# A change to a kernel

A Trainium2 kernel in raw Bass. Each change is traced through the code before it is run; then its result is given, and at the end why.

## The inputs

From the reference program:

~~~python
D_MODEL = 1024
BATCH = 1
SEQ = 512
DEPTH = 2
GRID_W = 64
CTX_LEN = 256
HEAD_DIM = 64
BRANCH_W = 256
N_BRANCH = 4
A_Q_HEADS = 4
A_KV_HEADS = 2
D_Q_HEADS = 4
D_KV_HEADS = 2
FNET_GROUPS = 4
SGU_GROUPS = 4
GROUP_W = 64
CHUNK = 128
Q_BLOCK = 128
WINDOW = 128
ROPE_BASE = 10000.0
EPS = 1e-6
KV_W = 128
IN_SIZES = (BRANCH_W, KV_W, KV_W, BRANCH_W,
            BRANCH_W, KV_W, KV_W, BRANCH_W,
            BRANCH_W, BRANCH_W,
            BRANCH_W, BRANCH_W, BRANCH_W)
IN_W = 9 * BRANCH_W + 4 * KV_W
CHUNK_2 = 64
ROPE_THETA = 10000.0
NORM_EPS = 1e-6
F32 = jnp.float32
SSM_HEAD_DIM = 64
SSM_HEADS = D_MODEL // SSM_HEAD_DIM
SSM_INNER = SSM_HEADS * SSM_HEAD_DIM
SSM_STATE = 128
SSM_GROUPS = 2
CONV_WIDTH = 4
SSM_CONV_CH = SSM_INNER + 2 * SSM_GROUPS * SSM_STATE
DIFF_HEAD_DIM = 64
DIFF_HEADS = D_MODEL // (2 * DIFF_HEAD_DIM)
DIFF_WIDTH = DIFF_HEADS * 2 * DIFF_HEAD_DIM
EVEN_SIZES = (SSM_INNER, SSM_CONV_CH, SSM_HEADS, DIFF_WIDTH, DIFF_WIDTH, DIFF_WIDTH)
def setup_inputs(seed=0):
    out = dict(first_inputs(seed))
    for name, value in second_inputs(seed + 1).items():
        if name != "x":
            out[name + "_2"] = value
    return out
def setup_inputs(seed=0):
    import zlib
    import numpy as np
    out = dict(_drawn_inputs(seed))
    spreads = {}
    factors = {'ctx': 3.239,
     'norm_w': 6.703,
     'qn_a': 8.0,
     'kn_a': 8.0,
     'qn_d': 8.0,
     'kn_d': 8.0,
     'sink_d': 8.0,
     'b_sp': 8.0,
     'b_merge': 8.0,
     'norm_mix_2': 20.873,
     'ev_conv_b_2': 58.688,
     'ev_d_skip_2': 200.0,
     'ev_gate_norm_2': 64.0,
     'ev_subln_2': 64.0,
     'od_lam_re_2': 64.0,
     'od_lam_im_2': 37.272,
     'od_log_step_2': 42.32,
     'od_b_re_2': 54.544,
     'od_b_im_2': 54.12,
     'od_c_re_2': 53.008,
     'od_c_im_2': 54.224,
     'od_d_skip_2': 64.0,
     'od_b_glu_2': 200.0,
     'od_q_norm_2': 200.0,
     'od_kv_norm_2': 200.0,
     'norm_ffn_2': 34.674,
     'norm_final_2': 186.497,
     'ev_lambdas_2': 3.704}
    for name, (base, spread) in spreads.items():
        noise = np.random.default_rng([zlib.crc32(name.encode()), seed]).standard_normal(out[name].shape)
        drawn = base * np.exp(spread * noise) if base else spread * noise
        out[name] = jnp.asarray(drawn.astype(out[name].dtype))
    for name, factor in factors.items():
        out[name] = (out[name] * factor).astype(out[name].dtype)
    return out
~~~

## The kernel

This version passes the check below. Parts that the changes do not touch are left out, as marked.

~~~python
import concourse.bass as bass
from concourse import mybir
from contextlib import ExitStack
import numpy as np
F32 = mybir.dt.float32
I32 = mybir.dt.int32
F32R = mybir.dt.float32r
ACT = mybir.ActivationFunctionType
ALU = mybir.AluOpType
AX = mybir.AxisListType
P = 128
D = 1024
KD = D // P
SEQ = 512
CTX = 256
TOK = SEQ + CTX
XT_TILES = SEQ // P
TILES = TOK // P
DEPTH = 2
PANEL = 256
EPS = 1e-6
NEG = -3.0e38
BANK = 512
# ... lines 24 to 42 left out
        self.at, self.n = {}, 0
# ... lines 44 to 61 left out
def win_jobs(l):
    tiles = TILES if l == 0 else XT_TILES
    jobs = []
    for panel, kind in enumerate(WIN_KINDS):
        if kind in ("q", "z", "u"):
            jobs += [(panel, kind, m, "dve" if kind == "q" else "act") for m in range(2)]
        elif kind == "kv":
            jobs += [(panel, "k", 0, "dve")]
            jobs += [(panel, "vt", t, "dve") for t in range(TILES)]
        else:
            jobs += [(panel, kind, t, "dve" if kind == "f" else "act") for t in range(tiles)]
# ... lines 73 to 81 stand in the diff
    for _h, _k in enumerate(HALVES):
        GEMMS += [(f"up{_n}{_h}", [2] * _k), (f"down{_n}{_h}", [1] * KD)]
    if _n == 0:
        GEMMS += [("od_in", [2, 2, 2, 2, 2]), ("od_low", [4, 4, 12]), ("glu", [4]), ("od_out", [2] * 4)]
WHOLE = ("ada", "od_in", "od_low", "glu", "od_out")
PANEL0, JOB0, DONE, SPLITS, IS_SPLIT = {}, {}, [], [], []
for _name, _counts in GEMMS:
# ... lines 89 to 95 stand in the diff
           "mix1", "odin", "s5w", "s5s", "s5o", "nq", "nkv", "odlow", "mla", "glu", "odout", "ffn1", "up10", "down10", "up11",
           "down11", "final"]
ENDED = {name: n + 1 for n, name in enumerate(STAGES)}
NORMS = [("l0", 8), ("l1", 8), ("mix0", 8), ("gate", 8), ("ffn0", 8), ("mix1", 8), ("q", 3), ("kv", 2),
         ("ffn1", 8), ("final", 8)]
NORM0 = {n: sum(k for _, k in NORMS[:i]) for i, (n, _) in enumerate(NORMS)}
NORMI = {n: i for i, (n, _) in enumerate(NORMS)}
def attention_units(l):
    units = [(b, t, h) for b in range(2) for t in range(XT_TILES) for h in range(4)]
    if l == 0:
        units += [(b, t, h) for b in range(2) for t in range(XT_TILES, TILES) for h in range(4)]
# ... lines 107 to 116 left out
def build(nc, xt, ctxt, cvec, pack1, pack_c, w_fnet, w_ada, w_in, w_br, w_merge, w_out,
          pos, pack2, s5_bc, ev_w_in, ev_w_out, od_w_in, w_glu, w_uq, w_ukv, od_w_out, ffn_gate, ffn_up, ffn_down, out):
    ctx = ExitStack()
    with ctx:
        def sem(name):
            return ctx.enter_context(nc.semaphore(name))
        psum = ctx.enter_context(nc.psum_tensor("psum", [P, 8 * BANK], F32))
        where, placed = [0], [0]
# ... lines 125 to 137 left out
        def take(*shape, at=None):
            if at is None:
                at = where[0]
                where[0] += -(-int(np.prod(shape)) // 16) * 16
            return place(at, shape, F32)
# ... lines 143 to 149 left out
        brs = take(KD, PANEL)
        brs_at = where[0] - KD * PANEL
        sil = take(KD, 2)
        ada = take(DEPTH, 3, KD, 2)
# ... lines 154 to 156 left out
        h_at = where[0]
        h_parts = parts(KD, TOK, at=(h_at, h_at + KD * TOK))
        mrg_parts = parts(KD, TOK, at=(h_at, h_at + KD * TOK))
        where[0] = h_at + 2 * KD * TOK
        gate = take(4, 2, TOK)
        gate_at = where[0] - 8 * TOK
        mrg_at = where[0]
        qk = take(6, TOK)
        vv = take(2, TILES, P)
        mrg = take(KD, TOK, at=mrg_at)
        U = take(2, TOK, at=brs_at)
        otok = take(2, 2 * P, at=brs_at + 2 * TOK)
        gs = take(2, TOK, at=where[0])
# ... lines 170 to 175 stand in the diff
            ap = pk1[:, a:a + n]
            if len(shape) > 1:
# ... lines 178 to 183 left out
        ada_first = [take(KD, PANEL, at=h_at + n * 2048) for n in range(6)] + [take(KD, PANEL, at=gate_at + n * 2048) for n in range(2)]
        sq1, rs1, ts1 = take(2, TOK, at=mrg_at), take(TOK, at=mrg_at + 2 * TOK), take(2, TOK, at=mrg_at + 3 * TOK)
        q_sq, q_rs, t1 = take(3, TOK, at=w_at), take(3 * TOK, at=w_at + 3 * TOK), take(3, TOK, at=w_at + 6 * TOK)
        cs_x, cs_c = take(XT_TILES, 2, SEQ, at=w_at), take(2, 2 * CTX, at=w_at + 7168)
# ... lines 188 to 264 left out
        NORM_AT = {name: (sq1, rs1, ts1) if name in ("l0", "l1") else (sq3, rs3, None) if name in ("q", "kv") else (sq2, rs2, ts2)
                   for name, _ in NORMS}
        u_dram = nc.dram_tensor("u_steps", (SEQ, SEQ), F32, kind="Internal").ap()
        ident, ones = c1("ident"), c1("ones")
        ident2, ones2 = c2("ident"), c2("ones")
        c_loaded = sem("c_loaded")
        x_loaded = sem("x_loaded")
# ... lines 272 to 282 stand in the diff
        mrg_high, mrg_split = sem("mrg_high"), sem("mrg_split")
        act_order, dve_order = sem("act_order"), sem("dve_order")
        silu_ready = sem("silu_ready")
# ... lines 286 to 288 left out
        win_free = {"act": sem("win_free_act"), "dve": sem("win_free_dve")}
# ... lines 290 to 404 left out
        def panel(q):
            return q % 2, 16 * (q // 2 + 1)
        def slot_view(s, k, n):
            return ring[:, s, 0:k * n].rearrange("p (k n) -> p k n", k=k)
        def split_view(q, k, n):
            s = (SPLITS[q] - 1) % 2
            return [w[:, s, 0:k * n].rearrange("p (k n) -> p k n", k=k) for w in w_parts]
# ... lines 412 to 420 stand in the diff
                q0 = PANEL0[stage]
                per = DONE[q0 + 1] - (DONE[q0 - 1] if q0 else 0)
                for s in range(2):
                    free(q0 + s)
                    sp.dma_start(slot_view((q0 + s) % 2, k, n), src(0, s)).then_inc(panel_loaded[(q0 + s) % 2], 16)
                with sp.Fori(1, iters) as i:
                    for s in range(2):
                        if IS_SPLIT[q0]:
                            sp.wait_ge(panel_split, i * 2 + (SPLITS[q0 + s] - 2))
                        else:
                            sp.wait_ge(gemm_done, i * per + (DONE[q0 + s] - per))
                        sp.dma_start(slot_view((q0 + s) % 2, k, n), src(i, s)).then_inc(panel_loaded[(q0 + s) % 2], 16)
            def load_panel(q, dst, src):
                free(q)
                sp.dma_start(dst, src).then_inc(panel_loaded[q % 2], 16)
            def cols_of(w):
                v = w.rearrange("(k p) n -> p k n", p=P)
                return lambda i, s: v[:, :, bass.ds(i * 2 * PANEL + s * PANEL, PANEL)]
            sp.dma_start(xT[:, :, 0:SEQ], xt).then_inc(x_loaded, 16)
            sp.dma_start(xT[:, :, SEQ:TOK], ctxt).then_inc(x_loaded, 16)
# ... lines 441 to 447 stand in the diff
                    for g in range(2):
# ... lines 449 to 478 stand in the diff
                        else:
                            sp.wait_ge(panel_split, i * 4 + (SPLITS[q0 + r] - 2))
                        sp.dma_start(slot_view(s, KD, PANEL), mg_v[:, :, bass.ds(i * PANEL + r * D, PANEL)])\
                            .then_inc(panel_loaded[s], 16)
                merge_turn(0, True)
                with sp.Fori(1, 4) as i:
                    merge_turn(i, False)
                stream(f"wout{l}", cols_of(w_out[l]), KD, PANEL, 2)
            def cols2(w, k0=0):
                v = w.rearrange("(k p) n -> p k n", p=P)
                return lambda i, s: v[:, :, bass.ds(i * 2 * PANEL + s * PANEL, PANEL)]
            after(sp, "merge1")
            sp.dma_start(pk2, pack2).then_inc(pack2_loaded, 16)
            ev_v = ev_w_in[0].rearrange("(k p) n -> p k n", p=P)
            stream("ev_zx", lambda i, s: ev_v[:, :, bass.ds(i * 2 * PANEL + s * PANEL, PANEL)], KD, PANEL, 5)
# ... lines 494 to 526 left out
            sp.wait_ge(final_ready, 8)
            sp.dma_start(out, hT).then_inc(out_stored, 16)
            sp.wait_ge(out_stored, 16)
        @block.tensor
        def _(pe):
            mm = nc.tensor.matmul
            ones_now = [ones]
            def ready(q):
                s, n = panel(q)
                pe.wait_ge(panel_loaded[s], n)
                return s
            def turn_ready(q, i):
                s, n = panel(q)
                pe.wait_ge(panel_loaded[s], i * 16 + n)
                return s
            def split_ready(q, k=KD, n=PANEL, i=None):
                pe.wait_ge(panel_split, SPLITS[q] if i is None else i + SPLITS[q])
                return split_view(q, k, n)
# ... lines 545 to 559 left out
            def ada_job(p, w):
                for m in range(2):
                    o = 7 * BANK + 64 + 4 * p + 2 * m
# ... lines 563 to 568 stand in the diff
                before = {e: sum(1 for j in win_jobs(0) if j[3] == e) if l else 0 for e in freed}
# ... lines 570 to 581 stand in the diff
                        last = product(psum[:, b:b + SEQ], weights, lambda part, k: h_parts[part][:, k, 0:SEQ])
                        if l == 0 or kind == "k":
# ... lines 584 to 587 left out
            def qk_norm(l):
                for b in range(2):
# ... lines 590 to 593 left out
                    for t in range(3):
                        if l == 0 or t == 2:
                            last = mm(psum[:, 3 * BANK + t * CTX:3 * BANK + (t + 1) * CTX], c1("block_ones"),
# ... lines 597 to 603 left out
            def attention(l):
                units = attention_units(l)
                base = UNITS0[l]
                def scores(u):
                    b, t, h = units[u]
                    first, n_x, _ = unit_keys(b, t)
# ... lines 610 to 635 left out
                def mix(u):
                    b, t, h = units[u]
                    blocks = unit_keys(b, t)[2]
# ... lines 639 to 647 stand in the diff
                                  vv[:, b, blk, 64 * (h // 2):64 * (h // 2) + 64], start=j == 0, stop=j == len(blocks) - 1)
                    last.then_inc(mixed, 1)
# ... lines 650 to 658 left out
            def fourier(l):
                for pr in range(2):
                    for c, m in enumerate(("cos_c", "nsin_c")):
                        last = mm(psum[:, 7 * BANK + (2 * pr + c) * P:7 * BANK + (2 * pr + c + 1) * P], c1(m), wf[:, l, pr, :],
                                  start=True, stop=True)
                last.then_inc(fnet_w, 1)
                pe.wait_ge(cs_loaded, 16 + 32 * l)
                for pr in range(2):
                    for c in range(2):
                        o = (2 * pr + c) * BANK
                        for t in range(XT_TILES):
                            last = mm(psum[:, o:o + BANK], bf[:, t, pr * P:(pr + 1) * P], cs_x[:, t, c, :],
                                      start=t == 0, stop=t == XT_TILES - 1)
                    if l == 0:
                        pe.wait_ge(cs_loaded, 32)
                        for t in range(2):
                            last = mm(psum[:, (4 + pr) * BANK:(5 + pr) * BANK], bf[:, XT_TILES + t, pr * P:(pr + 1) * P],
                                      cs_c[:, t, :], start=t == 0, stop=t == 1)
                    last.then_inc(dft_time, 1)
                pe.wait_ge(fnet_w_copied, l + 1)
                for pr in range(2):
# ... lines 680 to 683 left out
                    if l == 0:
                        for c in range(2):
                            last = mm(psum[:, o + BANK:o + BANK + CTX], wfc[:, pr, c, :], ff[:, pr, c, SEQ:TOK],
                                      start=c == 0, stop=c == 1)
                    last.then_inc(dft_done, 1)
            def spatial(l):
                for pr in range(2):
                    for m in range(TILES if l == 0 else XT_TILES):
# ... lines 692 to 697 left out
            def merge(l):
                q0 = PANEL0[f"merge{l}"]
                width = TOK if l == 0 else SEQ
                def turn(i, first):
                    for r in range(4):
                        w = split_ready(q0 + r, i=i * 4)
                        for m in range(2):
                            n = 2 * r + m
                            if n >= 2 or not first:
                                pe.wait_ge(merge_used, i * 8 + (32 * l + n - 1))
                            o = m * 4 * BANK
                            weights = lambda part, k: w[part][:, k, m * P:(m + 1) * P]
# ... lines 710 to 717 stand in the diff
                                if l == 0:
                                    last = mm(psum[:, o + 3 * BANK:o + 3 * BANK + CTX], lw, gate[:, r, k, SEQ:TOK],
# ... lines 720 to 724 left out
            def wout(l):
                q0 = PANEL0[f"wout{l}"]
                def turn(i, first):
                    for s in range(2):
                        w = split_ready(q0 + s, i=i * 2)
                        for m in range(2):
# ... lines 731 to 733 left out
                            elif n == 0:
# ... lines 735 to 744 left out
            pe.wait_ge(pack_loaded, 16 * 9)
            for l in range(DEPTH):
# ... lines 747 to 756 stand in the diff
                qk_norm(l)
                stage_end("pe", pe)
# ... lines 759 to 764 left out
                merge(l)
# ... lines 766 to 1105 left out
        def _(act):
# ... lines 1107 to 1109 left out
            f(sil, sil, ACT.Silu).then_inc(silu_ready, 1)
            act.wait_ge(x_loaded, 32)
# ... lines 1112 to 1121 left out
            def shift(l):
                for k in range(KD):
                    act.wait_ge(scaled, KD * l + k + 1)
                    for a, (lo, hi) in enumerate(((0, SEQ), (SEQ, TOK))):
                        last = f(h_parts[0][:, k, lo:hi], ts1[:, k % 2, lo:hi], ACT.Identity, bias=ada[:, l, 0, k, a:a + 1])
# ... lines 1127 to 1130 left out
                    f(mrg_parts[0][:, k, 0:width], mrg[:, k, 0:width], ACT.Copy).then_inc(mrg_high, 1)
            def win(l):
# ... lines 1133 to 1139 stand in the diff
                        br = {2: 0, 5: 1, 7: 2, 10: 3}[p]
                        last = f(gate[:, br, m, 0:width], psum[:, b:b + width], ACT.Silu)
                    elif kind == "u":
# ... lines 1143 to 1145 left out
                    last.then_inc(win_free["act"], 1)
# ... lines 1147 to 1206 left out
            def merge(l):
                width = TOK if l == 0 else SEQ
                bm = c1("b_merge", DEPTH, 4, KD)
                def turn(i, first):
                    for r in range(4):
                        for m in range(2):
                            n = 2 * r + m
                            act.wait_ge(gemm_done, i * 8 + (JOB0[f"merge{l}"] + n + 1))
# ... lines 1215 to 1217 left out
                            f(gs[:, m, 0:width], psum[:, o:o + width], ACT.Sigmoid,
                              bias=bm[:, l, r, bass.ds(i * 2 + m, 1)]).then_inc(gate_sig, 1)
# ... lines 1220 to 1240 left out
            def ev_zx():
                for n in range(8):
                    act.wait_ge(gemm_done, JOB0["ev_zx"] + n + 1)
# ... lines 1244 to 1286 left out
            def ev_qkv():
# ... lines 1288 to 1291 left out
                for n in range(16):
                    act.wait_ge(gemm_done, JOB0["ev_qk"] + n + 1)
# ... lines 1294 to 1296 left out
                for n in range(16):
                    act.wait_ge(gemm_done, JOB0["ev_v"] + n + 1)
# ... lines 1299 to 1342 left out
            def ffn_up_(n, h):
                base = KF * n + h * HALVES[0]
                def turn(i, first):
                    for m in range(2):
                        act.wait_ge(gemm_done, i * 4 + (JOB0[f"up{n}{h}"] + m + 1))
# ... lines 1348 to 1350 left out
                    for m in range(2):
                        act.wait_ge(hid_raw, i * 2 + (base + m + 1))
                        f(hid_parts[0][:, bass.ds(i * 2 + m, 1), :].rearrange("p o n -> p (o n)"), th[:, m, :], ACT.Copy).then_inc(hid_high, 1)
# ... lines 1354 to 1361 left out
            def od_in():
# ... lines 1363 to 1372 left out
                for n in range(10):
                    act.wait_ge(gemm_done, JOB0["od_in"] + n + 1)
# ... lines 1375 to 1401 left out
            def od_low():
                for h in range(MLAH):
                    act.wait_ge(gemm_done, JOB0["od_low"] + h + 1)
                    f(qm[0:96, h, :], psum[0:96, (h % 4) * BANK:(h % 4 + 1) * BANK], ACT.Copy).then_inc(qm_raw, 1)
                for n in range(12):
                    act.wait_ge(gemm_done, JOB0["od_low"] + 8 + n + 1)
# ... lines 1408 to 1412 left out
            def glu():
                for m in range(4):
                    act.wait_ge(gemm_done, JOB0["glu"] + m + 1)
# ... lines 1416 to 1426 left out
        @block.vector
# ... lines 1428 to 1438 stand in the diff
                                             op0=ALU.add, op1=ALU.mult))
            def norm(name, width, dim):
# ... lines 1441 to 1446 stand in the diff
                order(v.reciprocal(rs[:, 0:width], rs[:, 0:width]))
# ... lines 1448 to 1454 stand in the diff
                    for a, (lo, hi) in enumerate(((0, SEQ), (SEQ, TOK))):
                        last = v.scalar_tensor_tensor(out=h_parts[1][:, k, lo:hi], in0=ts1[:, k % 2, lo:hi], scalar=ada[:, l, 0, k, a:a + 1],
                                                      in1=h_parts[0][:, k, lo:hi].bitcast(F32), op0=ALU.add, op1=ALU.subtract)
                    return last
                for k in range(KD + 1):
                    if k < KD:
                        for a, (lo, hi) in enumerate(((0, SEQ), (SEQ, TOK))):
# ... lines 1462 to 1467 left out
            def split_merged(l):
                width = TOK if l == 0 else SEQ
                for k in range(KD):
                    dve.wait_ge(mrg_high, KD * l + k + 1)
# ... lines 1472 to 1481 stand in the diff
                    if kind in ("q", "k"):
                        t = 3 * br + (m if kind == "q" else 2)
                        last = v.tensor_copy(qk[:, t, 0:width], psum[:, b:b + width])
                    elif kind == "vt":
                        last = v.tensor_copy(vv[:, br, m, :], psum[:, b + P:b + PANEL])
# ... lines 1487 to 1492 stand in the diff
                rc = q_rs[:, 3 * SEQ:3 * TOK].rearrange("p (t n) -> p t n", t=3)
                t_x = t1[:, 0:3, 0:SEQ]
                for b in range(2):
                    n = 2 * l + b
                    dve.wait_ge(qk_summed, n + 1)
                    lo = 0 if l == 0 else 2 * CTX
                    v.tensor_scalar(q_rs[:, 0:3 * SEQ], psum[:, 0:3 * SEQ], 1.0 / 64, EPS, ALU.mult, ALU.add)
                    v.tensor_scalar(q_rs[:, 3 * SEQ + lo:3 * TOK], psum[:, 3 * SEQ + lo:3 * TOK], 1.0 / 64, EPS,
                                    ALU.mult, ALU.add).then_inc(qk_var, 1)
# ... lines 1502 to 1518 left out
            def attention(l):
                units = attention_units(l)
                base = UNITS0[l]
                def maxes(u):
                    b, t, h = units[u]
                    first, n_x, blocks = unit_keys(b, t)
# ... lines 1525 to 1555 left out
                for u in range(len(units) + 2):
# ... lines 1557 to 1560 left out
                    if u >= 2:
                        outputs(u - 2)
# ... lines 1563 to 1572 stand in the diff
                    dve.wait_ge(dft_done, 2 * l + pr + 1)
                    g = gate[:, 2, pr, 0:width]
                    v.tensor_tensor(g, psum[:, 2 * pr * BANK:2 * pr * BANK + width], g, ALU.mult)
            def spatial(l):
                tiles = TILES if l == 0 else XT_TILES
                for pr in range(2):
# ... lines 1579 to 1582 left out
                    order(v.tensor_tensor(w.rearrange("p (m c) -> p m c", m=tiles),
                                          psum[:, o:o + tiles * P].rearrange("p (m c) -> p m c", m=tiles), b, ALU.add))
# ... lines 1585 to 1587 left out
            def merge(l):
                width = TOK if l == 0 else SEQ
                def turn(i):
                    for r in range(4):
                        for m in range(2):
# ... lines 1593 to 1595 left out
                            acc = mrg[:, bass.ds(i * 2 + m, 1), 0:width].rearrange("p o n -> p (o n)")
                            if r == 0:
                                v.tensor_tensor(acc, gs[:, m, 0:width], y, ALU.mult).then_inc(merge_used, 1)
                            else:
# ... lines 1600 to 1603 left out
                                v.tensor_tensor(acc, acc, tmp[:, m, 0:width], ALU.add).then_inc(merge_added, 1)
                with dve.Fori(0, 4) as i:
                    turn(i)
            def wout(l):
                with dve.Fori(0, 2) as i:
                    for n in range(4):
                        dve.wait_ge(gemm_done, i * 4 + (JOB0[f"wout{l}"] + n + 1))
# ... lines 1611 to 1668 left out
            def ev_zx():
                taps = c2("conv_w", 12, 4)
                for n in range(12):
                    b = ((8 + n) % 6) * BANK
                    dve.wait_ge(gemm_done, JOB0["ev_zx"] + 8 + n + 1)
# ... lines 1674 to 1715 left out
            def ssd_heads():
                tri = c2("tri").unsqueeze(1).broadcast_to([P, NCH, P])
                ch = lambda a: a.rearrange("p (c t) -> p c t", c=NCH)
                def mask(h):
# ... lines 1720 to 1722 left out
                    v.tensor_tensor(ch(tm[:, h % 2, :]), ch(bcs[:, h % 2, :]), tri, ALU.add).then_inc(masked, 1)
# ... lines 1724 to 1742 left out
            def ev_qkv():
                l4 = c2("lambdas", 2, 2, 64)
                order(v.tensor_tensor(lam_products, l4[:, :, 0, :], l4[:, :, 1, :], ALU.mult))
                v.tensor_reduce(lamw[:, 0:2], lam_products, AX.X, ALU.add).then_inc(lam_dot, 1)
# ... lines 1747 to 1752 left out
                for n in range(16):
# ... lines 1754 to 1757 left out
                    v.tensor_tensor(qk2[:, n, :], qk2[:, n, :], swp, ALU.add).then_inc(roped, 1)
# ... lines 1759 to 1803 left out
            def subln():
                r = vd.rearrange("p c n -> p (c n)")
                order(v.tensor_scalar(cols[:, 16:17], c2("subln"), 1.0 - LAM_INIT, None, ALU.mult))
                for h in range(8):
                    dve.wait_ge(sub_summed, h + 1)
                    v.tensor_scalar(r[:, h * SEQ:(h + 1) * SEQ], psum[:, h * BANK:(h + 1) * BANK], 1.0 / P, EPS, ALU.mult, ALU.add).then_inc(sub_var, 1)
# ... lines 1810 to 1819 left out
                for n in range(KD):
                    dve.wait_ge(gemm_done, JOB0["ev_out"] + KD + n + 1)
                    v.tensor_tensor(xT[:, n, 0:SEQ], psum[:, n * BANK:(n + 1) * BANK], xT[:, n, 0:SEQ], ALU.add)
            def residual(stage, per, banks, signal, iters):
                with dve.Fori(0, iters) as i:
                    for n in range(banks):
                        dve.wait_ge(gemm_done, i * per + (JOB0[stage] + n + 1))
                        x = xT[:, bass.ds(i * banks + n, 1), 0:SEQ].rearrange("p o n -> p (o n)")
                        v.tensor_tensor(x, psum[:, n * BANK:(n + 1) * BANK], x, ALU.add).then_inc(signal, 1)
            def ffn_up_(n, h):
                base = KF * n + h * HALVES[0]
                tile = lambda part, i, m: hid_parts[part][:, bass.ds(i * 2 + m, 1), :].rearrange("p o n -> p (o n)")
                def turn(i):
                    for m in range(2):
                        dve.wait_ge(gate_silu, i * 2 + (base + m + 1))
                        dve.wait_ge(gemm_done, i * 4 + (JOB0[f"up{n}{h}"] + 2 + m + 1))
# ... lines 1836 to 1844 left out
            def od_in():
# ... lines 1846 to 1878 left out
                def turn_by(re_out, im_out, re, im, c, s, ns):
                    order(tt(tw[:, 0], re, wide(c), ALU.mult))
                    order(tt(tw[:, 1], im, wide(s), ALU.mult))
                    tt(re_out, tw[:, 0], tw[:, 1], ALU.add).then_inc(dve_order, 1)
                    order.n += 1
                    dve.wait_ge(dve_order, order.n)
# ... lines 1885 to 1928 left out
            def s5_states():
# ... lines 1930 to 1936 left out
                v.tensor_tensor_scan(flat(s_in), flat(r8), flat(zz), 0.0, ALU.mult, ALU.add).then_inc(s5_rot_ready, 1)
# ... lines 1938 to 1942 left out
            def s5_outputs():
                for t in range(4):
                    dve.wait_ge(y_turned, t + 1)
                    v.scalar_tensor_tensor(out=yg[:, t, :], in0=uT[:, t, :], scalar=c2("s5_skip")[:, t:t + 1],
                                           in1=psum[:, (4 + t) * BANK:(5 + t) * BANK], op0=ALU.mult, op1=ALU.add).then_inc(s5_skipped, 1)
            def od_low():
                r = slice(0, 96)
                for h in range(MLAH):
# ... lines 1951 to 1953 left out
                    v.tensor_tensor(qm[r, h, :], qm[r, h, :], swm[r], ALU.add).then_inc(qm_roped, 1)
# ... lines 1955 to 1977 left out
        def _(pool):
            g = nc.gpsimd
            g.memset(wf, 0.0).then_inc(fnet_zeroed, 1)
            g.memset(zero, 0.0).then_inc(zeroed, 1)
            pool.wait_ge(zeroed, 1)
            def split(s, n, raw_slot, loads, number):
                raw, high, low = ring[:, raw_slot, 0:n], w_parts[0][:, s, 0:n], w_parts[1][:, s, 0:n]
                pool.wait_ge(panel_loaded[raw_slot], loads)
                g.tensor_tensor(high, raw, zero.broadcast_to([P, n]), ALU.add).then_inc(panel_high, 1)
                pool.wait_ge(panel_high, number)
                g.tensor_tensor(low, raw, high.bitcast(F32), ALU.subtract).then_inc(panel_split, 1)
            def splits(stage, n, count):
                q0 = PANEL0[stage]
                number = SPLITS[q0]
                per = DONE[q0 + 1] - DONE[q0] if count > 1 else 0
                used = [q for q in range(q0) if IS_SPLIT[q]][-2:]
                for t in range(2):
                    if used:
                        pool.wait_ge(gemm_done, DONE[used[t]])
                    split((number - 1 + t) % 2, n, *panel(q0 + t), number + t)
                even = count - count % 2
                with pool.Fori(1, even // 2) as i:
                    for t in range(2):
                        q = q0 + t
                        pool.wait_ge(gemm_done, i * (2 * per) + (DONE[q] - 2 * per))
                        split((number - 1 + t) % 2, n, q % 2, i * 16 + panel(q)[1], i * 2 + (number + t))
                if count % 2:
                    q = q0 + even
# ... lines 2006 to 2013 stand in the diff
                    split((SPLITS[q] - 1) % 2, KD * PANEL, *panel(q), SPLITS[q])
                after(pool, f"spat{l}")
                splits(f"merge{l}", KD * PANEL, 16)
# ... lines 2017 to 2023 left out
            def ffn(n):
                for h, k_tiles in enumerate(HALVES):
# ... lines 2026 to 2063 left out
def tables1(i):
# ... lines 2065 to 2073 left out
    cs_c = np.stack([c2, s2], 1) / np.sqrt(CTX)
# ... lines 2075 to 2154 left out
def kernel(**inputs):
# ... lines 2156 to 2159 left out
    args = [nc.dram_tensor(f"in_{k}", a.shape, mybir.dt.from_np(a.dtype), kind="ExternalInput").ap() for k, a in arrays.items()]
    args.append(nc.dram_tensor("out_x", (P, KD, SEQ), F32, kind="ExternalOutput").ap())
# ... lines 2162 to 2165 left out
~~~

## The check

Each version is built for the chip and then run in the instruction-level simulator with its race detector on. The run must end, and the outputs must be finite and agree with the reference within bounds. A version can fail by a data race, a semaphore race, a deadlock, NaN or inf, wrong values, a read of memory that it has not written, or a refusal by the build. The simulator fills memory that was never written with NaN and refuses most reads of bytes that still belong to an earlier tile.

## Change 1, to the kernel above

~~~diff
--- before.py
+++ after.py
@@ -73,9 +73,22 @@
     return jobs
 def per_panel(jobs, panels):
     return [sum(1 for j in jobs if j[0] == p) for p in range(panels)]
+ADA_FIRST = 8
+ADA_AFTER = [2] * 7 + [1] * 2 + [0] * 2
+ADA_GROUP = [[ADA_FIRST + sum(ADA_AFTER[:p]) + j for j in range(n)] for p, n in enumerate(ADA_AFTER)]
+ADA_BY_DVE = ADA_FIRST // 2
+def ada_at(n):
+    jobs = win_jobs(0)
+    p = jobs[n][0]
+    odd = [j for j in range(1, len(jobs), 2) if jobs[j][0] == p]
+    return ADA_GROUP[p - 1] if p and n == odd[0] else []
+def ada_column(panel):
+    n = [n for n in range(len(win_jobs(0))) if panel in ada_at(n)][0]
+    return (n % 4) * 2 * BANK + BANK + CTX + 4 * (panel - ADA_FIRST)
 GEMMS = []
 for _l in range(DEPTH):
-    GEMMS += [(f"win{_l}", per_panel(win_jobs(_l), 11))] + [("ada", [1] * 16)] * (_l == 0)
+    for _p, _n in enumerate(per_panel(win_jobs(_l), 11)):
+        GEMMS += [(f"win{_l}.{_p}", [_n])] + [(f"ada.{_p}", [0] * ADA_AFTER[_p])] * (_l == 0)
     GEMMS += [(f"merge{_l}", [2] * 16), (f"wout{_l}", [2] * 4)]
 GEMMS += [("ev_zx", [2] * 10), ("ev_qk", [2] * 8), ("ev_v", [4] * 4), ("ev_out", [2] * 8)]
 for _n in range(2):
@@ -89,7 +102,7 @@
     PANEL0[_name], JOB0[_name] = len(DONE), DONE[-1] if DONE else 0
     for _c in _counts:
         DONE.append((DONE[-1] if DONE else 0) + _c)
-        IS_SPLIT.append(_name not in WHOLE)
+        IS_SPLIT.append(_name.split(".")[0] not in WHOLE)
         SPLITS.append((SPLITS[-1] if SPLITS else 0) + IS_SPLIT[-1])
 STAGES = [f"{s}{_l}" for _l in range(DEPTH) for s in ("norm", "win", "qk", "att", "four", "spat", "merge", "wout")]
 STAGES += ["mix0", "zx", "prep", "states", "heads", "gate", "qkv", "diff", "evout", "ffn0", "up00", "down00", "up01", "down01",
@@ -170,6 +183,7 @@
         tmp = take(2, TOK, at=where[0] + 2 * TOK)
         bf = take(TILES, PANEL)
         cv = take(TILES, PANEL)
+        ada_acc = take(3, 2, PANEL, at=where[0] - TILES * PANEL)
         pk1 = take(PACK1.n)
         def c1(name, *shape):
             a, n = PACK1.at[name]
@@ -272,11 +286,13 @@
         pack_loaded = sem("pack_loaded")
         fnet_zeroed = sem("fnet_zeroed")
         panel_loaded = [sem("panel_loaded0"), sem("panel_loaded1")]
-        br_loaded = sem("br_loaded")
+        br_loaded = [sem(f"br_loaded{r}") for r in range(4)]
         out_stored = sem("out_stored")
         gemm_done = sem("gemm_done")
         done = {e: sem(f"stage_done_{e}") for e in ("pe", "act", "dve")}
-        ada_loaded, ada_first_done, zeroed = sem("ada_loaded"), sem("ada_first_done"), sem("zeroed")
+        ada_loaded = [sem(f"ada_loaded{n}") for n in range(ADA_FIRST // 2)]
+        ada_weighed, ada_summed = sem("ada_weighed"), sem("ada_summed")
+        ada_first_done, zeroed = sem("ada_first_done"), sem("zeroed")
         panel_high, panel_split = sem("panel_high"), sem("panel_split")
         cs_loaded = sem("cs_loaded")
         shifted = sem("shifted")
@@ -412,9 +428,12 @@
         @block.sync
         def _(sp):
             sp.dma_start(sil, cvec).then_inc(c_loaded, 16)
+            ada_q = [PANEL0[f"ada.{p}"] + j for p, n in enumerate(ADA_AFTER) for j in range(n)]
             def free(q):
                 if q >= 2 and IS_SPLIT[q - 2]:
                     sp.wait_ge(panel_split, SPLITS[q - 2])
+                elif q - 2 in ada_q:
+                    sp.wait_ge(ada_weighed, ADA_BY_DVE + ada_q.index(q - 2) + 1)
                 elif q >= 2:
                     sp.wait_ge(gemm_done, DONE[q - 2])
             def stream(stage, src, k, n, iters):
@@ -441,7 +460,7 @@
             sp.dma_start(pk1, pack1).then_inc(pack_loaded, 16)
             ada_v = w_ada.rearrange("l (k p) n -> p l k n", p=P)
             for n in range(8):
-                sp.dma_start(ada_first[n], ada_v[:, 0, :, n * PANEL:(n + 1) * PANEL]).then_inc(ada_loaded, 16)
+                sp.dma_start(ada_first[n], ada_v[:, 0, :, n * PANEL:(n + 1) * PANEL]).then_inc(ada_loaded[n // 2], 16)
             sp.wait_ge(fnet_zeroed, 1)
             for l in range(DEPTH):
                 for pr in range(2):
@@ -449,30 +468,34 @@
                         sp.dma_start(wf[64 * g:64 * g + 64, l, pr, 64 * g:64 * g + 64],
                                      w_fnet[l, 2 * pr + g]).then_inc(pack_loaded, 16)
             for l in range(DEPTH):
-                q0 = PANEL0[f"win{l}"]
                 win_v = w_in[l].rearrange("(k p) n -> p k n", p=P)
                 for p in range(11):
-                    load_panel(q0 + p, slot_view((q0 + p) % 2, KD, PANEL), win_v[:, :, p * PANEL:(p + 1) * PANEL])
+                    q = PANEL0[f"win{l}.{p}"]
+                    load_panel(q, slot_view(q % 2, KD, PANEL), win_v[:, :, p * PANEL:(p + 1) * PANEL])
+                    if l == 0:
+                        for j, a in enumerate(ADA_GROUP[p]):
+                            q = PANEL0[f"ada.{p}"] + j
+                            load_panel(q, slot_view(q % 2, KD, PANEL), ada_v[:, a // 12, :, a % 12 * PANEL:(a % 12 + 1) * PANEL])
                 after(sp, f"qk{l}")
                 sp.dma_start(cs_x.rearrange("p t c n -> p (t c n)"), pack_c[:, 0:4096]).then_inc(cs_loaded, 16)
                 if l == 0:
-                    q0 = PANEL0["ada"]
-                    for j in range(16):
-                        load_panel(q0 + j, slot_view((q0 + j) % 2, KD, PANEL),
-                                   ada_v[:, (8 + j) // 12, :, (8 + j) % 12 * PANEL:((8 + j) % 12 + 1) * PANEL])
                     after(sp, "att0")
                     sp.dma_start(cs_c.rearrange("p t n -> p (t n)"), pack_c[:, 4096:5120]).then_inc(cs_loaded, 16)
                 q0 = PANEL0[f"merge{l}"]
                 mg_v = w_merge[l].rearrange("(k p) n -> p k n", p=P)
                 br_v = w_br[l].rearrange("r (k p) n -> p (r k) n", p=P)
                 def merge_turn(i, first):
+                    def br_panel(r):
+                        sp.dma_start(brs[:, 2 * r:2 * r + 2, :], br_v[:, 2 * r:2 * r + 2, bass.ds(i * PANEL, PANEL)])\
+                            .then_inc(br_loaded[r], 16)
                     for r in range(4):
-                        if r == 0 and not first:
-                            sp.wait_ge(gemm_done, i * 8 + JOB0[f"merge{l}"])
-                        elif r == 2 and first:
+                        if not first:
+                            sp.wait_ge(gemm_done, i * 8 + (JOB0[f"merge{l}"] + 2 * r - 6))
+                            br_panel(r)
+                        elif r == 2:
                             after(sp, f"spat{l}")
-                        if r == (2 if first else 0):
-                            sp.dma_start(brs, br_v[:, :, bass.ds(i * PANEL, PANEL)]).then_inc(br_loaded, 16)
+                            for n in range(4):
+                                br_panel(n)
                         s = (q0 + r) % 2
                         if first:
                             free(q0 + r)
@@ -563,6 +586,13 @@
                     for k in range(KD):
                         last = mm(psum[:, o:o + 2], w[:, k, m * P:(m + 1) * P], sil[:, k, :], start=k == 0, stop=k == KD - 1)
                 return last
+            def ada_sum(j, o):
+                pe.wait_ge(ada_weighed, j + 1)
+                for m in range(2):
+                    for a in range(2):
+                        last = mm(psum[:, o + 2 * m + a:o + 2 * m + a + 1], ada_acc[:, j % 3, a, m * P:(m + 1) * P], ones[:, 0:1],
+                                  start=True, stop=True)
+                last.then_inc(ada_summed, 1)
             def win(l):
                 jobs = win_jobs(l)
                 freed = {"act": 0, "dve": 0}
@@ -570,12 +600,15 @@
                 at = -1
                 for n, (p, kind, m, _) in enumerate(jobs):
                     if p != at:
-                        at, w = p, split_ready(PANEL0[f"win{l}"] + p)
+                        at, w = p, split_ready(PANEL0[f"win{l}.{p}"])
                     if n >= 4:
                         e = jobs[n - 4][3]
                         freed[e] += 1
                         pe.wait_ge(win_free[e], before[e] + freed[e])
                     b = (n % 4) * 2 * BANK
+                    if l == 0:
+                        for a in ada_at(n):
+                            ada_sum(ADA_BY_DVE + a - ADA_FIRST, ada_column(a))
                     tile = slice(m * P, (m + 1) * P)
                     if kind in ("q", "z", "u", "k"):
                         weights = lambda part, k: w[part][:, k, tile]
@@ -639,9 +672,6 @@
                     pe.wait_ge(turned_copied, base + l + u + 1)
                     if u >= 2:
                         pe.wait_ge(o_scaled, base + u - 1)
-                    if l == 0 and u % 2 and u < 32:
-                        q = PANEL0["ada"] + u // 2
-                        ada_job(8 + u // 2, slot_view(ready(q), KD, PANEL)).then_inc(gemm_done, 1)
                     o = (6 + u % 2) * BANK
                     for j, blk in enumerate(blocks):
                         last = mm(psum[:, o:o + 64], probT[:, u % 2, j * P:(j + 1) * P],
@@ -710,8 +740,8 @@
                             product(psum[:, o:o + SEQ], weights, lambda part, k: h_parts[part][:, k, 0:SEQ])
                             if l == 0:
                                 product(psum[:, o + SEQ:o + TOK], weights, lambda part, k: h_parts[part][:, k, SEQ:TOK])
-                            if n == 0:
-                                pe.wait_ge(br_loaded, i * 16 + 64 * l + 16)
+                            if m == 0:
+                                pe.wait_ge(br_loaded[r], i * 16 + 64 * l + 16)
                             for k in range(2):
                                 lw = brs[:, 2 * r + k, m * P:(m + 1) * P]
                                 last = mm(psum[:, o + 2 * BANK:o + 3 * BANK], lw, gate[:, r, k, 0:SEQ], start=k == 0, stop=k == 1)
@@ -747,10 +777,13 @@
                 norm(f"l{l}", TOK)
                 if l == 0:
                     pe.wait_ge(silu_ready, 1)
-                    pe.wait_ge(ada_loaded, 16 * 8)
-                    for p in range(8):
-                        last = ada_job(p, ada_first[p])
+                    for n in range(ADA_FIRST // 2):
+                        pe.wait_ge(ada_loaded[n], 32)
+                        last = ada_job(2 * n, ada_first[2 * n])
+                        if n:
+                            ada_sum(n - 1, 7 * BANK + 64 + 4 * (2 * n - 1))
                     last.then_inc(ada_first_done, 1)
+                    ada_sum(ADA_FIRST // 2 - 1, 7 * BANK + 64 + 4 * (ADA_FIRST - 1))
                 stage_end("pe", pe)
                 win(l)
                 stage_end("pe", pe)
@@ -1133,7 +1166,7 @@
                 for n, (p, kind, m, e) in enumerate(win_jobs(l)):
                     if e != "act":
                         continue
-                    act.wait_ge(gemm_done, JOB0[f"win{l}"] + n + 1)
+                    act.wait_ge(gemm_done, JOB0[f"win{l}.0"] + n + 1)
                     b = (n % 4) * 2 * BANK
                     width = TOK if l == 0 else SEQ
                     if kind == "z":
@@ -1428,11 +1461,30 @@
         def _(dve):
             v = nc.vector
             order = Order(dve, dve_order)
-            def modulation(p0, p1):
+            dve.wait_ge(pack_loaded, 16 * 9)
+            dve.wait_ge(x_loaded, 32)
+            def modulation(p0, p1, o):
                 t0, t1_ = 2 * p0, 2 * p1
                 order(v.tensor_tensor(ada.rearrange("p l s k a -> p (l s k) a")[:, t0:t1_, :],
-                                      psum[:, 7 * BANK + 64 + 2 * t0:7 * BANK + 64 + 2 * t1_].rearrange("p (m a) -> p m a", a=2),
+                                      psum[:, o:o + 2 * (t1_ - t0)].rearrange("p (m a) -> p m a", a=2),
                                       c1("b_ada")[:, t0:t1_].unsqueeze(2).broadcast_to([P, t1_ - t0, 2]), ALU.add))
+            def weigh(w, j):
+                if j >= 3:
+                    dve.wait_ge(ada_summed, j - 2)
+                for k in range(KD):
+                    for a in range(2):
+                        acc = ada_acc[:, j % 3, a, :]
+                        if k:
+                            dve.wait_ge(dve_order, order.n - 1)
+                        if k == 0:
+                            last = v.tensor_scalar(acc, w[:, k, :], sil[:, k, a:a + 1], None, ALU.mult)
+                        else:
+                            last = v.scalar_tensor_tensor(out=acc, in0=w[:, k, :], scalar=sil[:, k, a:a + 1], in1=acc, op0=ALU.mult, op1=ALU.add)
+                        if (k, a) == (KD - 1, 1):
+                            last.then_inc(ada_weighed, 1)
+                        else:
+                            last.then_inc(dve_order, 1)
+                            order.n += 1
             def norm_scale(l):
                 order(v.scalar_tensor_tensor(out=asc[:, l], in0=ada[:, l, 1], scalar=1.0,
                                              in1=c1("norm_w", DEPTH, KD)[:, l, :].unsqueeze(2).broadcast_to([P, KD, 2]),
@@ -1441,6 +1493,11 @@
                 b, k_tiles = NORM0[name], dict(NORMS)[name]
                 n = NORMI[name]
                 rs = NORM_AT[name][1]
+                if name == "l0":
+                    dve.wait_ge(silu_ready, 1)
+                    for j in range(ADA_BY_DVE):
+                        dve.wait_ge(ada_loaded[j], 32)
+                        weigh(ada_first[2 * j + 1], j)
                 dve.wait_ge(summed, b + k_tiles)
                 v.tensor_scalar(rs[:, 0:width], psum[:, 0:width], 1.0 / dim, EPS, ALU.mult, ALU.add).then_inc(var_ready, 1)
                 dve.wait_ge(std_ready, n + 1)
@@ -1448,7 +1505,8 @@
             def scale(l):
                 if l == 0:
                     dve.wait_ge(ada_first_done, 1)
-                    modulation(0, 8)
+                    dve.wait_ge(ada_summed, ADA_BY_DVE)
+                    modulation(0, ADA_FIRST, 7 * BANK + 64)
                     norm_scale(0)
                 def low(k):
                     dve.wait_ge(shifted, KD * l + k + 1)
@@ -1472,10 +1530,17 @@
                     v.tensor_tensor(mrg_parts[1][:, k, 0:width], mrg[:, k, 0:width], mrg_parts[0][:, k, 0:width].bitcast(F32),
                                     ALU.subtract).then_inc(mrg_split, 1)
             def win(l):
+                at = -1
                 for n, (p, kind, m, e) in enumerate(win_jobs(l)):
+                    if l == 0 and p != at:
+                        at = p
+                        for j, a in enumerate(ADA_GROUP[p]):
+                            s, loads = panel(PANEL0[f"ada.{p}"] + j)
+                            dve.wait_ge(panel_loaded[s], loads)
+                            weigh(slot_view(s, KD, PANEL), ADA_BY_DVE + a - ADA_FIRST)
                     if e != "dve":
                         continue
-                    dve.wait_ge(gemm_done, JOB0[f"win{l}"] + n + 1)
+                    dve.wait_ge(gemm_done, JOB0[f"win{l}.0"] + n + 1)
                     b = (n % 4) * 2 * BANK
                     width = TOK if l == 0 or kind == "k" else SEQ
                     br = p // 3
@@ -1487,6 +1552,12 @@
                     else:
                         last = v.tensor_copy(bf[:, m, :], psum[:, b:b + PANEL])
                     last.then_inc(win_free["dve"], 1)
+                if l == 0:
+                    dve.wait_ge(win_free["act"], sum(1 for j in win_jobs(0) if j[3] == "act"))
+                    dve.wait_ge(ada_summed, ADA_BY_DVE + sum(ADA_AFTER))
+                    for a in range(ADA_FIRST, ADA_FIRST + sum(ADA_AFTER)):
+                        modulation(a, a + 1, ada_column(a))
+                    norm_scale(1)
             def qk_norm(l):
                 w = c1("qk_w", DEPTH, 6)
                 rx = q_rs[:, 0:3 * SEQ].rearrange("p (t n) -> p t n", t=3)
@@ -1563,10 +1634,6 @@
                         if u - 2 >= 6 and u % 4 == 0:
                             gates((u - 8) // 4, u - 2)
                 gates(len(units) // 4 - 1, len(units))
-                if l == 0:
-                    dve.wait_ge(gemm_done, DONE[PANEL0["ada"] + 15])
-                    modulation(8, 24)
-                    norm_scale(1)
             def fourier(l):
                 width = TOK if l == 0 else SEQ
                 for pr in range(2):
@@ -2006,8 +2073,7 @@
                     pool.wait_ge(gemm_done, DONE[q - 2])
                     split((number - 1) % 2, n, *panel(q), SPLITS[q])
             for l in range(DEPTH):
-                q0 = PANEL0[f"win{l}"]
-                for q in range(q0, q0 + 11):
+                for q in [PANEL0[f"win{l}.{p}"] for p in range(11)]:
                     before = [b for b in range(q) if IS_SPLIT[b]][-2:]
                     if len(before) == 2:
                         pool.wait_ge(gemm_done, DONE[before[0]])
~~~

### Trace

**Step 1. The hunks in order.**
- Tables: `ADA_FIRST = 8`, `ADA_AFTER = [2]*7+[1]*2+[0]*2` (16 panels), `ada_at`, `ada_column`. `GEMMS` gets `win{l}.{p}` and `ada.{p}` with zero jobs.
- `IS_SPLIT` tests the name before the dot.
- `ada_acc` (3,2,256) is laid over `cv`.
- Semaphores: four `br_loaded`, four `ada_loaded`, `ada_weighed`, `ada_summed`.
- SP: `free` gains an ada case, ada loads sit between win loads, and brs is loaded per r.
- PE: `ada_sum` added in norm and win. The attention ada job is gone, and the merge waits on `br_loaded[r]`.
- ACT: only the name of the job base changes.
- DVE: start waits, `modulation` with a PSUM offset, `weigh`, weighing in norm l0 and win 0, modulation moved from attention to the end of win 0.
- Pool: the win panel list is renumbered.

**Step 2. Job and panel numbers.** Layer 0 counts per panel are 2,7,2,2,7,2,6,2,2,6,2, so starts are 0,2,9,11,13,20,22,28,30,32,38 and the total is 40. The ring has 11+16 = 27 panels before merge0, as before, so later parities and load counts stay. `gemm_done` loses 16 counts, and no printed increment or wait for them remains. The later waits shown take `DONE` or `JOB0`. `DONE` repeats its value across zero-job panels, which is right for the pool's waits on split panels.

**Step 3. Does `weigh` respect its own dependencies?** At k=1,a=0 two increments have been made, and `dve.wait_ge(dve_order, order.n - 1)` covers k=0,a=0. At k=7,a=1 the latest increment is (7,0) and the one before is (6,1), the needed one. The last op increments `ada_weighed` only, and (7,0) precedes it on VectorE, whose queue is strict FIFO according to the Trainium skill (PSUM page). Operands are fp32 SBUF from partition 0, with a [P,1] scalar `sil` guarded by `silu_ready`. That is legal.

**Step 4. Arithmetic of `ada_sum`.** lhsT is acc[P,128] and rhs is `ones[:, 0:1]`, so output row r is the sum over partitions of acc[:, r]. The accumulator already sums over k, so this equals the eight-k product. The columns `o + 2m + a` match `64+4p+2m+a`. In norm, call n-1 uses panel 2n-1: j=0→1, 1→3, 2→5, and the final one →7. `ada_first[2*j+1]` agrees. `modulation(0, 8, ...)` reads 32 columns. Each one-matmul group has start=True; first_mm clears bits and not data, so neighbours keep their values.

**Step 5. Norm l0, can it lock?** DVE weighs j=0,1,2 freely; j=3 waits `ada_summed` 1. PE does ada_job(0), ada_job(2), ada_sum(0) (needs weighed 1), so sum 0 arrives. ada_sum(3) waits 4. `ada_loaded[n]` at 32 is both DMAs in full. `last.then_inc(ada_first_done, 1)` hangs on ada_job(6)'s last matmul, but DVE also waits `ada_summed` 4, which is later. Writes to h by ACT wait for `scaled`, after those waits, so `ada_first` is dead by then.

**Step 6. Win 0, slots of the ring.** q: win0=0, ada 8=1, ada 9=2, win1=3. Load q=2 waits for split of 0. Load q=3 waits `ada_weighed` 4+0+1=5, given by j=4 on q=1. Middle, p=5: its second ada needs win5 split; the pool needs panel 3's jobs, and DVE has finished every job below panel 5. Last: win8, ada 23, win9, win10; win10 waits for weighed 20. DVE waits for `panel_loaded[s]` at `16*(q//2+1)`, and the slot is not reloaded until it is weighed.

**Step 7. Accumulator rotation in win 0.** Group p has j=4+2p and 5+2p (p≤6). The second waits for `ada_summed` 3+2p, that is sum 2p+2, for p≥1 from group p-1, made by PE at the first odd job of panel p. Can PE get there? For p=1 that is job 3: split of win1 only, and `ada_weighed` 5 and 6 are past. For p=5 it is job 21, which needs win_free for job 17, in panel 4, already freed by DVE. At most one job of the panel precedes the odd one, so n-4 always lies in an earlier panel. p=8: j=19 needs 17 sums, made at job 29. No cycle.

**Step 8. `ada_acc` over `cv`.** Both are 1536 words. Panel 9 makes ACT write `cv[:, m, :]` (this line is left out; `cv` has TILES tiles, like `bf`). Tile 0 follows job 32; it overlays slot 0, whose last user j=18 was summed before job 31. Slot 1 (j=19) overlays tiles 2 and 3, written after jobs 34 and 35; its sum is issued before job 33 and matmuls complete in order. Slot 2 (j=17) was summed at job 29. Even the tightest overlap is ordered.

**Step 9. The PSUM parking columns.** Odd n gives bank 3 or 7, offset 256+4*(0..15). Job outputs end at b+TOK = offset 256 of that bank, so data stays. The sum is issued after the win_free wait, so no reader of job n-4 is in the bank; for job 3, PE is already past work that needs h, and h needs DVE's first modulation. At the end DVE waits for all ACT frees, which follow PE's last job 39, and for 20 sums, then reads each `ada_column(a)`.

**Step 10. What follows the modulation?** PE's qk_norm writes `3*BANK + t*CTX`, over parked columns. Could it run before the DVE reads? Its waits are left out. The squares it sums need qk, which DVE copies in win, and DVE itself first waits `qk_summed` in qk_norm, after the modulations. If the producer waits for the DVE stage count, the order holds; the printed lines show the pattern of `done` but not that wait.

**Step 11. ada consumers.** Layer 0 scale and shift use panels 0..7. The rest and `asc[:,1]` now come earlier than before; the ACT shift of layer 0 reads only `ada[:, 0, 0]`, so no overlap of bytes.

**Step 12. Branch weights.** Turn i, r waits for `i*8 + JOB0 + 2r - 6`, exactly the end of jobs 2r and 2r+1 of turn i-1, the last readers of `brs[:, 2r:2r+2]`. i=1, r=0: JOB0+2. i=3, r=3: JOB0+24. PE waits `i*16 + 64*l + 16` per r; four turns give 64 per layer. The first turn loads all four after spat, when U and otok are finished. SP has issued all ring loads of turn i-1 by then, so no lock. One DMA per semaphore is in flight.

**Step 13. Remaining.** DVE's opening wait for `pack_loaded` 144 needs only pool memset and SP. Eight extra semaphores are added; the full count is left out.

**Step 14. Weighing.** No printed line breaks. The riskiest new access is the DVE read of parked columns in banks 3 and 7, closed against win jobs by `dve.wait_ge(win_free["act"], ...)` and against qk_norm only by lines left out. The `cv` overlay is closed by the sum issued before job 33. The forecast is a pass.

Verdict before the run: it passes the check (chance of passing: 84 in 100).

### Result

The version failed with a semaphore race.

~~~text
SemaphoreRace: PE (I-3104) waits for semaphore $125 cs_loaded >= 16, which can be met by SP (I-128) (incremented it to 16) and also by SP (I-132) (incremented it to 32): on hardware the wait may pass after either.
~~~

## Trying a fix

The message says PE's wait for `cs_loaded` at 16 can be met by I-128's increment, raising the count to 16, or by I-132's, raising it to 32. They match the `cs_x` and `cs_c` loads of layer 0; the wait is `pe.wait_ge(cs_loaded, 16 + 32 * l)` in `fourier(0)`. `cs_c` follows `after(sp, "att0")`, but nothing in attention needs `cs_x` to have landed, and two DMAs are not ordered across engines. So 16 can mix counts of both. Deleting the sixteen ada loads between them, whose panels attention's ada jobs awaited, set it off; that chain likely ordered the loads. The repair can put the first completion before the second issue. A wait on SP does this for every reader. In layer 1 the wait at 48 counts all three loads; `br_loaded` and `ada_loaded` show no such slip.

~~~diff
--- before.py
+++ after.py
@@ -481,4 +481,5 @@
                 if l == 0:
                     after(sp, "att0")
+                    sp.wait_ge(cs_loaded, 16)
                     sp.dma_start(cs_c.rearrange("p t n -> p (t n)"), pack_c[:, 4096:5120]).then_inc(cs_loaded, 16)
                 q0 = PANEL0[f"merge{l}"]
~~~

SP now issues `cs_c` only after `cs_loaded` has reached 16, so the increment to 32 follows the one that PE counts. The new wait cannot lock: only the `cs_x` load, issued earlier, feeds it. Counts stay 16, 32 and 48, and no memory is added. The remaining risk is a later fault hidden by this one, such as another ordering that the removed ada loads supplied or wrong values from the parked columns. Chance of passing: 85 in 100.

The patched version passed the check.

The run confirms that the race is gone and that no second fault shows in this check; the patched version was not run on a chip. The patch cures the fault at the price of one overlap: `cs_c` can no longer be issued while `cs_x` is in flight. The cause says "Deleting the sixteen ada loads"; they were moved into the win stage. Another place to mend is PE's first wait, as `32 + 16 * l`.

## Why change 1 failed

An increment that a wait does not count is safe when it is ordered after the wait or after the increments that the wait counted. In the failing version the increment by `cs_c` is ordered after neither. The added SP wait supplies the second order.

Both lines also stand in the passing kernel. There SP issued the ada loads between the two DMAs, and PE waited for them in attention with `ready(q)`. The likely protection is that the checker takes those later loads of the same queue as proof that `cs_x` had finished.

On a chip (not run), the DMA page says that completions are not FIFO per issuing engine, and that two DMAs in flight on one semaphore can fill a count early. PE could then read part of `cs_x` before it lands, though attention leaves it long to land. The same page says that a semaphore increment lands only after every earlier write from its engine, and that a transfer over 128 partitions runs on all 16 engines. `cs_x` and the ada loads are such transfers, so the full count of an ada load, for which PE waited in attention, also showed that `cs_x` had landed.

The trace in hindsight. No step visited `cs_loaded`. Step 1 noted that "The attention ada job is gone" and step 2 followed only its `gemm_done` counts. The waits that left with it, `ready(q)` in attention, were never listed. It was assumed that moving the ada loads touched only ring slots and `gemm_done`. The diff prints the removed SP loop between the two loads of the tables, and the kernel prints PE's wait. A wait for less than the total that layer 0's two DMAs bring should have raised the question of what kept the two apart.

Step 12 applied the test of one DMA in flight per semaphore to `br_loaded` alone. Step 14's "No printed line breaks" is false. The panel, accumulator and column counts of steps 2 and 6 to 9 hold on recount.

To carry over. When a change moves DMA loads and their waits out from between two DMAs that share a semaphore, check every wait for less than the total count and name what still orders it before the later increment, or what orders that increment after the counted ones.
